# A change to a kernel

A Trainium2 kernel in Tile for eight cores. Each change is traced through the code before it is run; then its result is given, and at the end why.

## The inputs

From the reference program:

~~~python
D_MODEL = 1024
BATCH = 1
SEQ = 256
DEPTH = 2
GRID_W = 64
CTX_LEN = 256
BLOCK_Q = 128
RET_CHUNK = 128
ROPE_THETA = 10000.0
EPS = 1e-6
RET_HEADS = 8
RET_HEAD_DIM = 64
GQA_HEADS = 8
GQA_KV_HEADS = 2
GQA_HEAD_DIM = 64
GQA_GROUP = GQA_HEADS // GQA_KV_HEADS
MLA_HEADS = 8
MLA_Q_RANK = 384
MLA_KV_RANK = 256
MLA_NOPE = 64
MLA_ROPE = 32
MLA_V = 64
FFN_DIM = 2816
N_EXPERTS = 8
TOP_K = 2
EXPERT_DIM = 3584
RET_W = RET_HEADS * RET_HEAD_DIM
GQA_QW = GQA_HEADS * GQA_HEAD_DIM
GQA_KW = GQA_KV_HEADS * GQA_HEAD_DIM
L0_WIDTHS = (RET_W, RET_W, RET_W, RET_W, GQA_QW, GQA_KW, GQA_KW)
L0_IN = sum(L0_WIDTHS)
L0_SPLITS = tuple(int(v) for v in np.cumsum(L0_WIDTHS)[:-1])
L1_WIDTHS = (MLA_Q_RANK, MLA_KV_RANK, MLA_ROPE)
L1_IN = sum(L1_WIDTHS)
L1_SPLITS = tuple(int(v) for v in np.cumsum(L1_WIDTHS)[:-1])
kernel_name = "hybrid_retention_gqa_mla_moe_dit"
~~~

The reference program's inputs, by name, type and shape, before any split over the cores:

~~~text
x: bfloat16 [1, 256, 1024]
c: bfloat16 [1, 1024]
ctx: bfloat16 [1, 256, 1024]
c_ctx: bfloat16 [1024]
l0_ada_w: bfloat16 [1024, 6144]
l0_ada_b: bfloat16 [6144]
l0_norm1_g: bfloat16 [1024]
l0_norm2_g: bfloat16 [1024]
l0_w_in: bfloat16 [1024, 2816]
l0_ret_log_decay: bfloat16 [2, 8]
l0_q_norm_g: bfloat16 [64]
l0_k_norm_g: bfloat16 [64]
l0_w_out: bfloat16 [1024, 1024]
l0_ffn_w1: bfloat16 [1024, 2816]
l0_ffn_w3: bfloat16 [1024, 2816]
l0_ffn_w2: bfloat16 [2816, 1024]
l1_ada_w: bfloat16 [1024, 6144]
l1_ada_b: bfloat16 [6144]
l1_norm1_g: bfloat16 [1024]
l1_norm2_g: bfloat16 [1024]
l1_w_in: bfloat16 [1024, 672]
l1_q_lora_g: bfloat16 [384]
l1_kv_lora_g: bfloat16 [256]
l1_w_uq: bfloat16 [384, 768]
l1_w_ukv: bfloat16 [256, 1024]
l1_q_nope_g: bfloat16 [64]
l1_q_rope_g: bfloat16 [32]
l1_k_nope_g: bfloat16 [64]
l1_k_rope_g: bfloat16 [32]
l1_w_out: bfloat16 [512, 1024]
l1_router: bfloat16 [1024, 8]
l1_exp_w1: bfloat16 [8, 1024, 3584]
l1_exp_w3: bfloat16 [8, 1024, 3584]
l1_exp_w2: bfloat16 [8, 3584, 1024]
~~~

## The kernel

This version passes the check below. Parts that the changes do not touch are left out, as marked.

~~~python
import numpy as np
import concourse.bass as bass
from concourse import mybir
BF = mybir.dt.bfloat16
F32 = mybir.dt.float32
ACT = mybir.ActivationFunctionType
ALU = mybir.AluOpType
AX = mybir.AxisListType
GROUPS = [list(range(8))]
EPS = 1e-6
NE = 8
AXES = ("core_a", "core_b", "hbm")
DBG = None
def input_shard_spec():
    a = AXES
    return {
        "x": (None, a, None),
        "ctx": (None, a, None),
        "c": (None, a),
        "c_ctx": (a,),
        "l0_ada_w": (a, None),
        "l1_ada_w": (a, None),
        "l0_ffn_w1": (None, a),
        "l0_ffn_w3": (None, a),
        "l0_ffn_w2": (a, None),
        "l1_exp_w1": (None, None, a),
        "l1_exp_w3": (None, None, a),
        "l1_exp_w2": (None, a, None),
    }
def rope_tables(rot_dim):
    n = 256
    row = np.repeat(np.arange(4), 64).astype(np.float32)
    col = np.tile(np.arange(64), 4).astype(np.float32)
    ad = rot_dim // 2
    inv = (10000.0 ** (-np.arange(0, ad, 2, dtype=np.float32) / ad)).astype(np.float32)
    ang = np.concatenate([row[:, None] * inv, col[:, None] * inv], axis=-1)
    return (np.repeat(np.cos(ang), 2, axis=1).astype(np.float32),
            np.repeat(np.sin(ang), 2, axis=1).astype(np.float32))
def kernel(tc, ins, outs):
    nc = tc.nc
    V, S, G, T, SP = nc.vector, nc.scalar, nc.gpsimd, nc.tensor, nc.sync
    out = outs[0][0]
    cb_np, sb_np = rope_tables(64)
    cm_np, sm_np = rope_tables(32)
    cosb = nc.inline_tensor(cb_np, name="cosb")
    sinb = nc.inline_tensor(sb_np, name="sinb")
    csm = nc.inline_tensor(np.concatenate([cm_np, sm_np], axis=1), name="csm")
    ENG = [mybir.EngineType.PE, mybir.EngineType.Activation, mybir.EngineType.DVE]
    pid = SP.partition_id()
    with tc.sbuf_pool(name="sb", bufs=1) as P, \
         tc.psum_pool(name="ps", bufs=1) as PS, \
         tc.manual_schedule(engines={mybir.EngineType.SP}):
        END = {"cc": 0, "xtok": 0, "vst": 0, "lgst": 0, "ada0": 1, "ada1": 1, "wqk": 1, "wtk": 1, "lg": 1, "grow": 1, "tcb": 1, "tsb": 1,
               "tmm": 5, "tkr": 4, "rtr": 6, "wo0": 2, "fw13": 3, "fw2": 3.5, "wi1": 4, "wuq": 5, "wukv": 5, "wo1": 6,
               "ccf": 0, "cth": 0, "ch": 0, "scf": 0, "sc": 2, "vt": 1, "lgn": 4, "paa": 0, "pab": 1, "pac": 2, "pgc": 2, "smc": 2, "pga": 0, "pgb": 1, "sma": 0, "smb": 1,
               "xT": 2, "hf": 0, "h1": 1, "hA": 1, "lgf": 1, "dist": 1, "dA": 1, "dB": 1, "dt1": 1, "dt2": 1, "lg256": 1, "lgn1": 1,
               "tC": 1, "tS": 1, "growf": 5, "rqT": 1, "rkT": 1, "tok": 1, "sg": 1, "qs": 1, "qr": 1, "qn": 1, "qb": 1,
               "aqk": 1, "aqT": 1, "akT": 1, "sdx": 1, "sdc": 1, "cat": 1, "st6": 1, "mv": 1, "gv": 1, "grs": 1, "on": 1,
               "ganm": 1, "gap": 1, "gas": 1, "gar": 1, "oS": 1, "oR": 2, "x1": 4, "h2": 2, "hf2": 2, "hB": 3, "fa": 3.5, "fs": 3.5, "fr": 4,
               "x2": 6, "h3": 4, "hf3": 4, "lss": 4, "junk": 4, "lr": 4, "lat": 4, "kC": 4, "kS": 4, "krn": 4, "latf": 4, "latT": 5, "lA": 5,
               "nq": 5, "qro": 5, "mv1": 5, "nsq": 5, "rsq": 5, "nss": 5, "nr": 5, "gN": 5, "qC": 5, "qS": 5, "qcat": 5, "kn": 5, "qrs": 5,
               "mqT": 5, "mkT": 5, "manm": 5, "map": 5, "mas": 5, "mar": 5, "mo": 5, "moS": 6, "moR": 6, "h4f": 6, "h4": 6}
        CAP = 207 * 1024
        st = [0]
        placed = []
        ESTART = [3, 3, 3, 4, 5, 6, 7.1, 7.2]
        ESLOT = [0, 1, 2, 3, 4, 5, 0, 1]
        EBYTES = 7168 + 7168 + 8192
        for e in range(NE):
            placed.append((CAP - EBYTES * (ESLOT[e] + 1), EBYTES, ESTART[e], 7 + 0.1 * e))
        def sb(shape, dt, name, end=None):
            n = 2 if dt == BF else 4
            for x in shape[1:]:
                n *= x
            n = (n + 31) // 32 * 32
            a, b = st[0], END.get(name, 8) if end is None else end
            busy = sorted((o, m) for o, m, c, d in placed if c <= b and a <= d)
            if b <= 2:
                off = CAP - n
                for o, m in sorted(busy, key=lambda t: -(t[0] + t[1])):
                    if o < off + n and off < o + m:
                        off = o - n
                off = off // 32 * 32
            else:
                off = 0
                for o, m in busy:
                    if o < off + n and off < o + m:
                        off = o + m
            if not (0 <= off and off + n <= CAP): print("FAIL", name, n, a, b, [x for x in sorted(placed) if x[2] <= b and a <= x[3]])
            assert 0 <= off and off + n <= CAP, (name, off, n)
            placed.append((off, n, a, b))
            return P.tile(shape, dt, name=name, tag=name, offset=off)
        nt_ = [0]
        def tmp(shape, dt, name):
            nt_[0] += 1
            return sb(shape, dt, f"{name}_{nt_[0]}", end=st[0])
        bcount = [0]
        brange = [0, 8]
        def bank(dt=F32, at=None, n=1):
            if at is None:
                at = brange[0] + bcount[0] % (brange[1] - brange[0])
                bcount[0] += 1
            return PS.tile([128, n * (512 if dt == F32 else 1024)], dt, name=f"bank{at}", tag=f"bank{at}_{n}", offset=2048 * at)
        def dbg(name, ap):
            if DBG is not None:
                d = nc.dram_tensor("dbg_" + name, list(ap.shape), ap.dtype)
                nc.gpsimd.dma_start(out=d[:], in_=ap)
                DBG.append("dbg_" + name)
        def after(tile_elem, src_elem, eng=None):
            (eng or G).tensor_copy(tile_elem, src_elem)
        cc = sb([128, 2], BF, "cc")
        SP.dma_start(out=cc[:, 0:1], in_=ins["c"][0].unsqueeze(1))
        S.dma_start(out=cc[:, 1:2], in_=ins["c_ctx"][:].unsqueeze(1))
        ada0 = sb([128, 6144], BF, "ada0")
        SP.dma_start(out=ada0[:, 0:2048], in_=ins["l0_ada_w"][:, 0:2048])
        xtok = sb([64, 1024], BF, "xtok")
        SP.dma_start(out=xtok[0:32, :], in_=ins["x"][0])
        SP.dma_start(out=xtok[32:64, :], in_=ins["ctx"][0])
        lg = sb([128, 2], BF, "lg")
        for i in range(2):
            SP.dma_start(out=lg[:, i:i + 1],
                         in_=ins["l0_ret_log_decay"][i:i + 1, bass.ds(pid, 1)].broadcast_to([128, 1]))
        vst = sb([128, 128], BF, "vst")
        SP.dma_start(out=vst[0:48, :], in_=ins["l0_ada_b"].rearrange("(a p) -> a p", p=128))
        SP.dma_start(out=vst[48:96, :], in_=ins["l1_ada_b"].rearrange("(a p) -> a p", p=128))
        for i, k in enumerate(("l0_norm1_g", "l0_norm2_g", "l1_norm1_g", "l1_norm2_g")):
            SP.dma_start(out=vst[96 + 8 * i:104 + 8 * i, :], in_=ins[k].rearrange("(a p) -> a p", p=128))
        lgst = sb([5, 128], BF, "lgst")
        SP.dma_start(out=lgst[0:3, :], in_=ins["l1_q_lora_g"].rearrange("(a p) -> a p", p=128))
        SP.dma_start(out=lgst[3:5, :], in_=ins["l1_kv_lora_g"].rearrange("(a p) -> a p", p=128))
        wqk = sb([128, 8, 128], BF, "wqk")
        wtk = sb([128, 8, 320], BF, "wtk")
        grow = sb([128, 320], BF, "grow")
        tcb = sb([128, 2, 64], F32, "tcb")
        tsb = sb([128, 2, 64], F32, "tsb")
        tmm = sb([128, 2, 64], F32, "tmm")
        tkr = sb([64, 64], F32, "tkr")
        rtr = sb([128, 8, 8], BF, "rtr")
        goff = {}
        def head_loads(dep):
            after(wqk[0:1, 0, 0:1], dep)
            win = ins["l0_w_in"].rearrange("(k p) n -> p k n", p=128)
# ... lines 143 to 165 left out
        V.memset(one1[:], 1.0)
        zer = sb([128, 512], BF, "zer", end=6)
        V.memset(zer[:], 0.0)
        triU = sb([128, 128], BF, "triU")
        G.affine_select(out=triU[:], in_=one1[:], pattern=[[1, 128]], compare_op=ALU.is_gt, fill=0.0, base=0, channel_multiplier=-1)
# ... lines 171 to 175 left out
        iot = sb([128, 512], mybir.dt.float16, "iot")
        G.iota(iot[:], pattern=[[1, 512]], base=1, channel_multiplier=0, allow_small_or_imprecise_dtypes=True)
        onesd = sb([128, 128], BF, "onesd", end=6)
        V.memset(onesd[:], 1.0 / 1024)
        I32 = mybir.dt.int32
        def rsqrt(dst, src):
            shp = list(src.shape)
            yi = tmp(shp, I32, "yi")
            V.tensor_scalar(yi[:], src.bitcast(I32), -0.5, float(0x5f375a86), op0=ALU.mult, op1=ALU.add)
            y = yi[:].bitcast(F32)
            t = tmp(shp, F32, "yt")
            for i in range(2):
                V.tensor_tensor(out=t[:], in0=y, in1=y, op=ALU.mult)
                V.scalar_tensor_tensor(t[:], t[:], -0.5, src, op0=ALU.mult, op1=ALU.mult)
                V.scalar_tensor_tensor(dst if i == 1 else y, t[:], 1.5, y, op0=ALU.add, op1=ALU.mult)
# ... lines 191 to 209 left out
        def ada_part(rhs, psum, w, j0, j1):
            for j in range(j0, j1):
                T.matmul(psum[:, 4 * (j - j0):4 * (j - j0) + 4], lhsT=w[:, j * 128:(j + 1) * 128],
                         rhs=rhs[:].rearrange("p z t -> p (z t)"), start=True, stop=True)
        def allgather(dst, src, pattern):
            with tc.collective(replica_groups=GROUPS, shared_outs=[dst], sems=1) as cc_:
                (recv,) = cc_.sems
                n = cc_.remote_dma_broadcast_einops(dst, src, remote_sem=recv, repeat=pattern)
                cc_.wait_inc(recv, n, acquire=[dst])
        def alltoall(dst, src, pattern):
            with tc.collective(replica_groups=GROUPS, shared_outs=[dst], sems=1) as cc_:
                (recv,) = cc_.sems
                n = cc_.remote_dma_broadcast_einops(dst, src, remote_sem=recv, rearrange=pattern)
                cc_.wait_inc(recv, n, acquire=[dst])
        def warm_pe(n, src, at):
            wz = tmp([128, 128], BF, "wz")
            G.memset(wz[:], 0.0)
            after(wz[0:1, 0:1], src)
            pb = bank(at=at)
            for _ in range(n):
                T.matmul(pb[:], lhsT=wz[:], rhs=zer[:], start=True, stop=True)
        mod = [sb([128, 48, 2], F32, "mod0"), sb([128, 48, 2], F32, "mod1")]
        W = {}
        def weight_loads(dep):
# ... lines 234 to 254 left out
            W.update(wo0=wo0, fw1=fw1, fw3=fw3, fw2=fw2, wi1=wi1, wuq=wuq, wukv=wukv)
        def ada_exchange(parts, tag, rhs, fin=True):
            ncol = sum(2 * (p[3] - p[2]) for p in parts)
            pa = sb([128, ncol], F32, "pa" + tag)
            off = 0
            for ip, (l, w, j0, j1) in enumerate(parts):
                pb = bank(at=None if fin else 5 + ip)
                n = 2 * (j1 - j0)
                ada_part(rhs if fin else rhs[ip], pb, w, j0, j1)
                V.tensor_reduce(pa[:, off:off + n].rearrange("p (j t) -> p j t", t=2),
                                pb[:, 0:2 * n].rearrange("p (j z t) -> p j t z", z=2, t=2), axis=AX.X, op=ALU.add)
                off += n
            pg = sb([128, 8, ncol], F32, "pg" + tag)
            W["pg" + tag] = pg
# ... lines 269 to 271 left out
            def finish():
                sm = sb([128, ncol], F32, "sm" + tag)
                V.tensor_reduce(sm[:], pg[:].rearrange("p r f -> p f r"), axis=AX.X, op=ALU.add)
                off = 0
                for (l, w, j0, j1) in parts:
                    n = j1 - j0
                    V.tensor_tensor(out=mod[l][:, j0:j1, :], in0=sm[:, off:off + 2 * n].rearrange("p (j t) -> p j t", t=2),
                                    in1=vt[:, 48 * l + j0:48 * l + j1].unsqueeze(2).broadcast_to([128, n, 2]), op=ALU.add)
                    off += 2 * n
            if not fin:
                return finish
            finish()
        ada_exchange([(0, ada0, 0, 16)], "a", sc)
        gsc = [[sb([128, 8, 2], F32, f"gsc{l}{i}") for i in range(2)] for l in range(2)]
        def mk_gain(l, i):
            j = 8 + 24 * i
            V.scalar_tensor_tensor(gsc[l][i][:], mod[l][:, j:j + 8, :], 1.0,
                                   vt[:, 96 + 16 * l + 8 * i:104 + 16 * l + 8 * i].unsqueeze(2).broadcast_to([128, 8, 2]),
                                   op0=ALU.add, op1=ALU.mult)
# ... lines 291 to 296 left out
        def split(hi, lo, src):
            S.copy(hi, src)
            V.tensor_tensor(out=lo, in0=src, in1=hi, op=ALU.subtract)
        def norm_mod(dst, src, l, i, nt, tg, gain_first=True, pm=None):
            if pm is None:
                sq = tmp([128, 8, nt], BF, "sq" + tg)
                S.activation(sq[:], src, ACT.Square)
                pm = bank()
                for k in range(8):
                    T.matmul(pm[:, 0:nt], lhsT=onesd[:], rhs=sq[:, k, :], start=(k == 0), stop=(k == 7))
            ms = tmp([128, nt], F32, "ms" + tg)
            V.tensor_scalar(ms[:], pm[:, 0:nt], EPS, None, op0=ALU.add)
            r = tmp([128, nt], F32, "r" + tg)
            rsqrt(r[:], ms[:])
            xg = tmp([128, 8, nt], F32, "xg" + tg)
            s0 = mod[l][:, 24 * i:24 * i + 8, :]
            g0 = gsc[l][i][:]
            if nt == 64:
                v4 = lambda a: a.rearrange("p k (a t) -> p k a t", a=2)
                bc = lambda a: a.unsqueeze(3).broadcast_to([128, 8, 2, 32])
            else:
                v4 = lambda a: a
                bc = lambda a: a[:, :, 0:1].broadcast_to([128, 8, 32])
            rb = r[:].unsqueeze(1).broadcast_to([128, 8, nt])
            if gain_first:
                G.tensor_tensor(out=v4(xg[:]), in0=v4(src), in1=bc(g0), op=ALU.mult)
                V.tensor_tensor(out=xg[:], in0=xg[:], in1=rb, op=ALU.mult)
            else:
                V.tensor_tensor(out=xg[:], in0=src, in1=rb, op=ALU.mult)
                V.tensor_tensor(out=v4(xg[:]), in0=v4(xg[:]), in1=bc(g0), op=ALU.mult)
            V.tensor_tensor(out=v4(dst), in0=v4(xg[:]), in1=bc(s0), op=ALU.add)
        def residual(dst, psum, prev, gate, nt, sq, pm, k0, k1, kb=0):
            d, p, g = dst[:, k0:k1, :], psum[:, nt * (k0 - kb):nt * (k1 - kb)], gate[:, k0:k1]
            if nt == 64:
                V.tensor_tensor(out=d.rearrange("p k (a t) -> p k a t", a=2), in0=p.rearrange("p (k a t) -> p k a t", a=2, t=32), in1=g, op=ALU.mult)
            else:
                V.tensor_tensor(out=d, in0=p.rearrange("p (k t) -> p k t", t=nt), in1=g, op=ALU.mult)
            V.tensor_tensor(out=d, in0=d, in1=prev[:, k0:k1, :], op=ALU.add)
            S.activation(sq[:, k0:k1, :], d, ACT.Square)
            if pm is not None:
                for k in range(k0, k1):
                    T.matmul(pm[:, 0:nt], lhsT=onesd[:], rhs=sq[:, k, :], start=(k == 0), stop=(k == 7))
        hf = sb([128, 8, 64], F32, "hf")
        h1 = sb([128, 2, 8, 64], BF, "h1")
        warm_pe(11, gsc[0][0][0:1, 0, 0:1], 7)
        norm_mod(hf[:], xT[:], 0, 0, 64, "a", False)
        dbg("h1", hf[:])
        split(h1[:, 0], h1[:, 1], hf[:])
        ada1 = sb([128, 6144], BF, "ada1")
        hA = sb([128, 2, 8, 2, 8, 32], BF, "hA")
        with tc.collective(replica_groups=GROUPS, shared_outs=[hA[:]], sems=4) as cc_:
            for a in range(2):
                for z in range(2):
                    n = cc_.remote_dma_broadcast_einops(hA[:, z, :, a], h1[:, z, :, 32 * a:32 * a + 32], remote_sem=cc_.sems[2 * z + a],
                                                        repeat="R p k t -> S p k R t")
            after(ada0[0:1, 2048:2049], h1[0:1, 1, 7, 63:64])
            SP.dma_start(out=ada0[:, 2048:6144], in_=ins["l0_ada_w"][:, 2048:6144])
            after(ada1[0:1, 0:1], h1[0:1, 1, 7, 63:64])
            SP.dma_start(out=ada1[:], in_=ins["l1_ada_w"][:])
            for a in range(2):
                for z in range(2):
                    cc_.wait_inc(cc_.sems[2 * z + a], n, acquire=[hA[:, z, :, a]])
        st[0] = 1
        sc2 = sb([128, 2, 2], BF, "sc2", end=1)
        def late_ada(dep):
            after(sc2[0:1, 0, 0:1], dep, V)
            V.tensor_copy(sc2[:], sc[:])
            return ada_exchange([(0, ada0, 16, 48)], "b", [sc2], fin=False)
        lgf = sb([128, 2], F32, "lgf")
        V.tensor_copy(lgf[:], lg[:])
        dist = sb([128, 2, 256], F32, "dist")
        after(dist[0:1, 0, 0:1], h1[0:1, 1, 7, 63:64])
        G.iota(dist[:], pattern=[[-128, 2], [1, 256]], base=0, channel_multiplier=-1,
               allow_small_or_imprecise_dtypes=True)
        dA = sb([128, 2, 256], F32, "dA")
        dB = sb([128, 2, 256], F32, "dB")
        t1 = sb([128, 2, 256], F32, "dt1")
        t2 = sb([128, 2, 256], F32, "dt2")
        lg256 = sb([128, 2], F32, "lg256")
        V.tensor_scalar(lg256[:], lgf[:], 256.0, None, op0=ALU.mult)
        lgn1 = sb([128, 1], F32, "lgn1")
# ... lines 378 to 392 left out
        growf = sb([128, 320], F32, "growf")
        after(growf[0:1, 0:1], h1[0:1, 1, 7, 63:64])
        V.tensor_copy(growf[:], grow[:])
        V.tensor_scalar(growf[:, 0:64], growf[:, 0:64], 0.125, None, op0=ALU.mult)
# ... lines 397 to 401 left out
        def tok_lhs(hall, z, k, i):
            return hall[:, z, k].rearrange("p a r t -> p (a r t)")[:, 128 * i:128 * i + 128]
        ZK = [(z, k) for z in range(2) for k in range(8)]
# ... lines 405 to 417 left out
        def scale_rows(i0, i1):
            c = slice(2 * i0, 2 * i1)
            V.tensor_scalar(qs[:, c], qs[:, c], EPS, None, op0=ALU.add)
            rsqrt(qr[:, c], qs[:, c])
            V.tensor_tensor(out=aqk[:, i0:i1], in0=rp[:, i0:i1],
                            in1=qr[:, c].rearrange("p (i z) -> p i z", z=2).unsqueeze(3).broadcast_to([128, i1 - i0, 2, 64]), op=ALU.mult)
            for i in range(i0, i1):
                T.transpose(pq[:, i * 128:(i + 1) * 128], aqk[:, i].rearrange("p z d -> p (z d)"), idf[:])
            t = slice(128 * i0, 128 * i1)
            V.tensor_copy(aqT[:, t], pq[0:64, t])
            S.copy(akT[:, t], pq[64:128, t])
# ... lines 429 to 460 left out
        def attend(qT, kT, vtile, nq, keys, oname, dt):
# ... lines 462 to 464 left out
            for i in range(nq):
                lo, hi = keys(i)
                pS = bank()
                T.matmul(pS[:, 0:128 * (hi - lo)], lhsT=qT(i), rhs=kT[:, 128 * lo:128 * hi], start=True, stop=True)
                V.tensor_reduce(nms[:, i:i + 1], pS[:, 0:128 * (hi - lo)], axis=AX.X, op=ALU.max, negate=True)
                S.activation(prob[:, i, 0:128 * (hi - lo)], pS[:, 0:128 * (hi - lo)], ACT.Exp, bias=nms[:, i:i + 1],
                             accum_out=sums[:, i:i + 1])
# ... lines 472 to 499 left out
        def gscore(i, at):
            lo, hi = lohi(i)
            w = 128 * (hi - lo)
            pS = bank(at=at)
            T.matmul(pS[:, 0:w], lhsT=aqT[:, 128 * i:128 * i + 128], rhs=akT[:, 128 * lo:128 * hi], start=True, stop=True)
            V.tensor_reduce(nms[:, i:i + 1], pS[:, 0:w], axis=AX.X, op=ALU.max, negate=True)
            S.activation(prob[:, i, 0:w], pS[:, 0:w], ACT.Exp, bias=nms[:, i:i + 1], accum_out=sums[:, i:i + 1])
        def rscore_c(m, at):
            pB = bank(at=at)
            T.matmul(pB[:], lhsT=rkT[:, 256 + 128 * m:384 + 128 * m], rhs=rqT[:], start=True, stop=True)
            V.tensor_tensor(out=sdc[:, m, 0:256], in0=pB[:, 0:256], in1=dB[:, m, :], op=ALU.mult)
            V.tensor_tensor(out=sdc[:, m, 256:512], in0=pB[:, 256:512], in1=dA[:, m, :], op=ALU.mult)
        with tc.manual_schedule(engines={mybir.EngineType.SP, mybir.EngineType.PE, mybir.EngineType.DVE, mybir.EngineType.Activation}):
            pw_ = bank(at=7)
            for _ in range(5):
                T.matmul(pw_[:], lhsT=zer[:, 0:128], rhs=zer[:], start=True, stop=True)
            gscore(0, 1)
            pA = bank(at=0)
            for m in range(2):
                T.matmul(pA[:, 256 * m:256 * m + 256], lhsT=rkT[:, 128 * m:128 * m + 128], rhs=rqT[:, 0:256], start=True, stop=True)
            V.tensor_tensor(out=sdx[:].rearrange("p m n -> p (m n)"), in0=pA[:], in1=dA[:].rearrange("p m n -> p (m n)"), op=ALU.mult)
            rscore_c(0, 2)
# ... lines 522 to 526 left out
            for i in range(4):
# ... lines 528 to 530 left out
                blocks += [(sdc[:, m, 128 * i:128 * i + 128], rv[:, 2 + m, :]) for m in range(2)]
                for b_, (l, r) in enumerate(blocks):
                    T.matmul(po[:, 64 * i:64 * i + 64], lhsT=l, rhs=r, start=(b_ == 0), stop=(b_ == len(blocks) - 1))
            for i in range(4):
                lo, hi = lohi(i)
# ... lines 536 to 551 left out
            on = sb([128, 4, 64], F32, "on")
# ... lines 553 to 572 left out
        EW = []
        def load_expert(dep):
            e = len(EW)
            o = CAP - EBYTES * (ESLOT[e] + 1)
            w1 = P.tile([128, 8, 448], BF, name=f"ew1_{e}", tag=f"ew1_{e}", offset=o)
            w3 = P.tile([128, 8, 448], BF, name=f"ew3_{e}", tag=f"ew3_{e}", offset=o + 7168)
            w2 = P.tile([128, 4, 1024], BF, name=f"ew2_{e}", tag=f"ew2_{e}", offset=o + 14336)
            EW.append((w1, w3, w2))
            if dep is not None:
                after(w1[0:1, 0, 0:1], dep)
            SP.dma_start(out=w1[:], in_=ins["l1_exp_w1"][e].rearrange("(k p) n -> p k n", p=128))
            SP.dma_start(out=w3[:], in_=ins["l1_exp_w3"][e].rearrange("(k p) n -> p k n", p=128))
            SP.dma_start(out=w2[:, 0:3, :], in_=ins["l1_exp_w2"][e][0:384, :].rearrange("(k p) n -> p k n", p=128))
            SP.dma_start(out=w2[:, 3, :], in_=ins["l1_exp_w2"][e][320:448, :])
        st[0] = 2
        def gate_bc(l, j, nt):
            g = mod[l][:, 8 * j:8 * j + 8, :]
            if nt == 64:
                return g.unsqueeze(3).broadcast_to([128, 8, 2, 32])
            return g[:, :, 0:1].broadcast_to([128, 8, 32])
# ... lines 593 to 601 left out
        FT = ((0, 128), (128, 128), (256, 96))
# ... lines 603 to 605 left out
        with tc.manual_schedule(engines={mybir.EngineType.SP, mybir.EngineType.PE, mybir.EngineType.DVE, mybir.EngineType.Activation}):
# ... lines 607 to 615 left out
            for j in range(8):
                for r in range(8):
                    for z in range(2):
                        T.matmul(pw[j // 4][:, 64 * (j % 4):64 * (j % 4) + 64], lhsT=wo0[:, r, 128 * j:128 * j + 128], rhs=oR[:, z, r, :],
                                 start=(r == 0 and z == 0), stop=(r == 7 and z == 1))
            for p in range(2):
                kk = slice(4 * p, 4 * p + 4)
# ... lines 623 to 678 left out
        for f, (f0, fn) in enumerate(FT):
            p1 = bank()
            p3 = bank()
            for u in range(2):
                for z in range(2):
                    for pp_, fw in ((p1, fw1), (p3, fw3)):
                        for k in range(4):
                            T.matmul(pp_[0:fn, :], lhsT=fw[:, 4 * u + k, f0:f0 + fn], rhs=hB[u][z][:, :, k, :],
                                     start=(u == 0 and z == 0 and k == 0), stop=(u == 1 and z == 1 and k == 3))
            t1_ = tmp([128, 512], F32, "ft1")
            t3_ = tmp([128, 512], F32, "ft3")
# ... lines 690 to 704 left out
        fr = [sb([128, 8, 2, 2, 64], BF, f"fr{p}", end=4) for p in range(4)]
        x2 = sb([128, 8, 64], F32, "x2")
        fl3 = lambda a: a.rearrange("p r z k t -> p r (z k t)")
        with tc.collective(replica_groups=GROUPS, shared_outs=[f[:] for f in fr], sems=4) as cc_:
            for p in range(4):
                for j in (2 * p, 2 * p + 1):
                    pf = bank(at=4 + j % 4)
                    for f, fn in enumerate((128, 128, 96)):
                        for z in range(2):
                            T.matmul(pf[:], lhsT=fw2[0:fn, f, 128 * j:128 * j + 128], rhs=fa[0:fn, z, f, :],
                                     start=(f == 0 and z == 0), stop=(f == 2 and z == 1))
                    split(fs[p][:, :, 0, j % 2, :], fs[p][:, :, 1, j % 2, :], pf[:].rearrange("p (s t) -> p s t", t=64))
                n = cc_.remote_dma_broadcast_einops(fl3(fr[p][:]), fl3(fs[p][:]), remote_sem=cc_.sems[p], rearrange="R p S f -> S p R f")
# ... lines 718 to 720 left out
        sq2 = sb([128, 8, 64], BF, "sq2", end=4)
        xg2 = sb([128, 8, 64], F32, "xgl", end=4)
        h3 = sb([128, 2, 8, 64], BF, "h3", end=4)
        pl1 = bank(at=4)
        pl2 = bank(at=5)
        def piece_sum(p):
            pz = bank(at=p)
            for r in range(8):
                for z in range(2):
                    T.matmul(pz[:, 0:128], lhsT=ident[:], rhs=fr[p][:, r, z].rearrange("p k t -> p (k t)"),
                             start=(r == 0 and z == 0), stop=(r == 7 and z == 1))
            k = slice(2 * p, 2 * p + 2)
            gb = gsc[1][0][:, k, :].unsqueeze(3).broadcast_to([128, 2, 2, 32])
            residual(x2, pz, x1, gate_bc(0, 5, 64), 64, sq2, None, 2 * p, 2 * p + 2, 2 * p)
            V.tensor_tensor(out=v4(xg2[:, k]), in0=v4(x2[:, k]), in1=gb, op=ALU.mult)
            split(h3[:, 0, k, :], h3[:, 1, k, :], xg2[:, k])
        def piece_front(p):
            for k in (2 * p, 2 * p + 1):
                for z in range(2):
                    T.matmul(pl1[0:64, 0:384], lhsT=h3[:, z, k, :], rhs=wi1[:, k, 0:384], start=(k == 0 and z == 0), stop=(k == 7 and z == 1))
                    T.matmul(pl2[0:64, 0:288], lhsT=h3[:, z, k, :], rhs=wi1[:, k, 384:672], start=(k == 0 and z == 0), stop=(k == 7 and z == 1))
        with tc.manual_schedule(engines={mybir.EngineType.SP, mybir.EngineType.PE}):
            piece_sum(0)
            for p in range(1, 4):
                piece_sum(p)
                piece_front(p - 1)
            pm3 = bank(at=6)
            for k in range(8):
                T.matmul(pm3[0:64, 0:1], lhsT=sq2[:, k, :], rhs=onesd[:, 0:1], start=(k == 0), stop=(k == 7))
            piece_front(3)
        ms3 = sb([64, 1], F32, "ms3", end=4)
        V.tensor_scalar(ms3[:], pm3[0:64, 0:1], EPS, None, op0=ALU.add)
        r3 = sb([64, 1], F32, "r3", end=4)
        rsqrt(r3[:], ms3[:])
        dbg("x2", x2[:])
        st[0] = 4
        wo1 = sb([128, 4, 1024], BF, "wo1")
        load_expert(fr[3][0:1, 0, 0, 0, 0:1])
        after(wo1[0:1, 0, 0:1], fr[3][0:1, 0, 0, 0, 0:1])
        SP.dma_start(out=wo1[:], in_=ins["l1_w_out"].rearrange("(r p) n -> p r n", p=128))
        with tc.manual_schedule(engines={mybir.EngineType.SP, mybir.EngineType.PE, mybir.EngineType.DVE, mybir.EngineType.Activation}):
            u3 = sb([64, 672], F32, "u3", end=4)
            V.scalar_tensor_tensor(u3[:, 0:384], pl1[0:64, 0:384], r3[:], sWb[:, 0:384], op0=ALU.mult, op1=ALU.add)
            V.scalar_tensor_tensor(u3[:, 384:672], pl2[0:64, 0:288], r3[:], sWb[:, 384:672], op0=ALU.mult, op1=ALU.add)
            rtf = sb([128, 8, 8], F32, "rtf", end=6)
            G.tensor_copy(rtf[:], rtr[:])
            s4b = sb([128, 8, 32], F32, "s4b", end=4)
            after(s4b[0:1, 0, 0:1], r3[0:1, 0:1])
            G.tensor_copy(s4b[:], mod[1][:, 24:32, 0:1].broadcast_to([128, 8, 32]))
            psr = bank(at=3)
            for k in range(8):
                T.matmul(psr[0:32, 0:8], lhsT=s4b[:, k, :], rhs=rtf[:, k, :], start=(k == 0), stop=(k == 7))
            ps4 = [bank(at=h) for h in range(2)]
            for k in range(8):
                T.transpose(ps4[k // 4][0:32, 128 * (k % 4):128 * (k % 4) + 128], s4b[:, k, :], idf[:])
            lss = sb([64, 3], F32, "lss")
            junk = sb([64, 384], BF, "junk")
            S.activation(junk[:, 0:384], u3[:, 0:384], ACT.Square, scale=384.0 ** -0.5, accum_out=lss[:, 0:1])
            S.activation(junk[:, 0:256], u3[:, 384:640], ACT.Square, scale=256.0 ** -0.5, accum_out=lss[:, 1:2])
            S.activation(junk[:, 0:32], u3[:, 640:672], ACT.Square, scale=32.0 ** -0.5, accum_out=lss[:, 2:3])
            V.tensor_scalar(lss[:], lss[:], EPS, None, op0=ALU.add)
            lr = sb([64, 3], F32, "lr")
            rsqrt(lr[:], lss[:])
            lat = sb([64, 768], F32, "lat")
            V.memset(lat[:, 640:768], 0.0)
            V.tensor_scalar(lat[:, 0:384], u3[:, 0:384], lr[:, 0:1], None, op0=ALU.mult)
            S.mul(lat[:, 384:640], u3[:, 384:640], lr[:, 1:2])
            kC = sb([64, 32], F32, "kC")
            kS = sb([64, 32], F32, "kS")
# ... lines 790 to 839 left out
        for i in range(4):
            for z in range(2):
                for k in range(2):
                    T.matmul(pkv[:, 128 * i:128 * i + 128], lhsT=fl(lA[:, z, k])[:, 128 * i:128 * i + 128], rhs=wukv[:, k, :],
                             start=(k == 0 and z == 0), stop=(k == 1 and z == 1))
        pq1 = bank()
        for i in range(2):
            for z in range(2):
                for k in range(3):
                    T.matmul(pq1[:, 96 * i:96 * i + 96], lhsT=lQ[:, z, k].rearrange("p r t -> p (r t)")[:, 128 * i:128 * i + 128],
                             rhs=wuq[:, k, :], start=(k == 0 and z == 0), stop=(k == 2 and z == 1))
        nq = sb([128, 6, 64], F32, "nq")
        qro = sb([128, 2, 32], F32, "qro")
# ... lines 853 to 886 left out
        V.tensor_tensor(out=qro[:], in0=qro[:], in1=nr[:, 6:8].unsqueeze(2).broadcast_to([128, 2, 32]), op=ALU.mult)
        qrs = sb([128, 2, 32], F32, "qrs")
        V.tensor_tensor(out=qrs[:], in0=qro[:], in1=qS[:], op=ALU.mult)
        V.tensor_tensor(out=qro[:], in0=qro[:], in1=qC[:], op=ALU.mult)
        e2 = lambda a, e: a.rearrange("p i (d e) -> p i d e", e=2)[:, :, :, e]
        V.tensor_tensor(out=e2(qcat[:, :, 64:96], 0), in0=e2(qro[:], 0), in1=e2(qrs[:], 1), op=ALU.subtract)
        V.tensor_tensor(out=e2(qcat[:, :, 64:96], 1), in0=e2(qro[:], 1), in1=e2(qrs[:], 0), op=ALU.add)
        pqt = bank()
        for i in range(2):
            T.transpose(pqt[0:96, 128 * i:128 * i + 128], qcat[:, i, :], idf[:])
        pkt = bank()
        for i in range(4):
            T.transpose(pkt[0:64, 128 * i:128 * i + 128], kn[:, i, :], idf[:])
        mqT = sb([96, 256], F32, "mqT")
        V.tensor_copy(mqT[:], pqt[0:96, 0:256])
        mkT = sb([96, 512], F32, "mkT")
        S.copy(mkT[0:64, :], pkt[0:64, 0:512])
        G.tensor_tensor(out=mkT[64:96, :], in0=fl(lK[64:96, 0]), in1=fl(lK[64:96, 1]), op=ALU.add)
        pO1, rs1 = attend(lambda i: mqT[:, 128 * i:128 * i + 128], mkT, mv1, 2, lambda i: (0, 4), "ma", BF)
        mo = sb([128, 2, 2, 64], BF, "mo")
        V.tensor_tensor(out=mo[:], in0=pO1[:, 0:128].rearrange("p (i d) -> p i d", d=64).unsqueeze(2).broadcast_to([128, 2, 2, 64]),
                        in1=rs1[:].unsqueeze(2).unsqueeze(3).broadcast_to([128, 2, 2, 64]), op=ALU.mult)
        pmo = bank(BF)
        for i in range(2):
            T.transpose(pmo[:, 128 * i:128 * i + 128], mo[:, i].rearrange("p u d -> p (u d)"), ident[:])
        moS = sb([128, 8, 32], BF, "moS")
        V.tensor_copy(moS[:], pmo[:, 0:256].rearrange("p (s t) -> p s t", t=32))
        st[0] = 6
        moR = sb([128, 8, 32], BF, "moR")
        alltoall(moR[:], moS[:], "R p S f -> S p R f")
        load_expert(moR[0:1, 0, 0:1])
        x3 = sb([128, 8, 32], F32, "x3", end=6)
        sq3 = sb([128, 8, 32], BF, "sq3", end=6)
        xg4 = sb([128, 8, 32], F32, "xg4_", end=6)
        pm4 = bank()
        with tc.manual_schedule(engines={mybir.EngineType.SP, mybir.EngineType.PE, mybir.EngineType.DVE, mybir.EngineType.Activation}):
            mc = sb([128, 4, 32], BF, "mc", end=6)
            for u, cp in ((0, V.tensor_copy), (1, S.copy)):
                cp(mc[64 * u:64 * u + 64], moR[64 * u:64 * u + 64].rearrange("p (m u) t -> p m u t", u=2)[:, :, u])
            for j in range(8):
                if j % 4 == 0:
                    pw1 = bank()
                for r in range(4):
                    T.matmul(pw1[:, 32 * (j % 4):32 * (j % 4) + 32], lhsT=wo1[:, r, 128 * j:128 * j + 128], rhs=mc[:, r, :],
                             start=(r == 0), stop=(r == 3))
                if j % 4 == 3:
                    kk = slice(j - 3, j + 1)
                    residual(x3, pw1, x2[:, :, 0:32], gate_bc(1, 2, 32), 32, sq3, None, j - 3, j + 1, j - 3)
                    V.tensor_tensor(out=xg4[:, kk], in0=x3[:, kk], in1=gsc[1][1][:, kk, 0:1].broadcast_to([128, 4, 32]), op=ALU.mult)
            for k in range(8):
                T.matmul(pm4[0:32, 0:1], lhsT=sq3[:, k, :], rhs=onesd[:, 0:1], start=(k == 0), stop=(k == 7))
            dbg("x3", x3[:])
            ms4 = sb([32, 1], F32, "ms4", end=6)
            V.tensor_scalar(ms4[:], pm4[0:32, 0:1], EPS, None, op0=ALU.add)
            r4 = sb([32, 1], F32, "r4", end=6)
            rsqrt(r4[:], ms4[:])
            plg = bank()
            for k in range(8):
                T.matmul(plg[0:32, 0:8], lhsT=xg4[:, k, :], rhs=rtf[:, k, :], start=(k == 0), stop=(k == 7))
            ptk = bank(at=2, n=2)
            for k in range(8):
                T.transpose(ptk[0:32, 128 * k:128 * k + 128], xg4[:, k, :], idf[:])
            lgt = sb([32, 8], F32, "lgt")
            V.scalar_tensor_tensor(lgt[:], plg[0:32, 0:8], r4[:], sRb[:], op0=ALU.mult, op1=ALU.add)
            mx8 = sb([32, 8], F32, "mx8")
            ix8 = sb([32, 8], mybir.dt.uint32, "ix8")
            V.max_with_indices(mx8[:], ix8[:], lgt[:])
            ixf = sb([32, 2], F32, "ixf")
            V.tensor_copy(ixf[:], ix8[:, 0:2])
            io8 = sb([32, 8], F32, "io8")
            G.iota(io8[:], pattern=[[1, 8]], base=0, channel_multiplier=0, allow_small_or_imprecise_dtypes=True)
            dm = sb([32, 1], F32, "dm")
            V.tensor_tensor(out=dm[:], in0=mx8[:, 1:2], in1=mx8[:, 0:1], op=ALU.subtract)
            w2_ = sb([32, 2], F32, "w2_")
            S.activation(w2_[:, 1:2], dm[:], ACT.Exp)
            V.tensor_scalar(w2_[:, 0:1], w2_[:, 1:2], 1.0, None, op0=ALU.add)
            V.reciprocal(w2_[:, 0:1], w2_[:, 0:1])
            V.tensor_tensor(out=w2_[:, 1:2], in0=w2_[:, 1:2], in1=w2_[:, 0:1], op=ALU.mult)
            ga = sb([32, 2, 8], F32, "ga")
            for z in range(2):
                V.tensor_scalar(ga[:, z, :], io8[:], ixf[:, z:z + 1], w2_[:, z:z + 1], op0=ALU.is_equal, op1=ALU.mult)
            gm = sb([32, 2, 8], F32, "gm", end=6)
            V.tensor_tensor(out=gm[:, 0, :], in0=ga[:, 0, :], in1=ga[:, 1, :], op=ALU.add)
            mk2 = sb([32, 8], F32, "mk2", end=6)
            V.tensor_scalar(mk2[:], io8[:], ixf[:, 0:1], None, op0=ALU.is_equal)
            V.scalar_tensor_tensor(gm[:, 1, :], io8[:], ixf[:, 1:2], mk2[:], op0=ALU.is_equal, op1=ALU.add)
            warm = sb([32, 1], F32, "warm", end=6)
            S.activation(warm[:], dm[:], ACT.Silu)
        hK = sb([32, 1024], BF, "hK", end=6)
        after(hK[0:1, 0:1], gm[0:1, 0, 0:1])
        V.scalar_tensor_tensor(hK[:], ptk[0:32, :], r4[:], s4r[:], op0=ALU.mult, op1=ALU.add)
        gA = sb([128, 2, 2, 8], F32, "gA", end=7.3)
        hT = sb([128, 2, 1024], BF, "hT", end=7)
        with tc.collective(replica_groups=GROUPS, shared_outs=[gA[:], hT[:]], sems=4) as cc_:
            for z in range(2):
                n = cc_.remote_dma_broadcast_einops(gA[:, z].rearrange("p a e -> p (a e)"),
                                                    gm[16 * z:16 * z + 16].rearrange("p a e -> p (a e)"), remote_sem=cc_.sems[z],
                                                    repeat="R p f -> S (R p) f")
            for z in range(2):
                n = cc_.remote_dma_broadcast_einops(hT[:, z, :], hK[16 * z:16 * z + 16, :], remote_sem=cc_.sems[2 + z],
                                                    repeat="R p f -> S (R p) f")
            for z in range(2):
                cc_.wait_inc(cc_.sems[z], n, acquire=[gA[:, z]])
            for z in range(2):
                cc_.wait_inc(cc_.sems[2 + z], n, acquire=[hT[:, z, :]])
        pu = [bank(at=f) for f in range(4)]
        pgy = [bank(at=4, n=2), bank(at=6, n=2)]
        for b_ in pu:
            T.matmul(b_[:], lhsT=zer[:, 0:128], rhs=zer[:], start=True, stop=True)
        for b_ in pgy:
            for h in range(2):
                T.matmul(b_[:, 512 * h:512 * h + 512], lhsT=zer[:, 0:128], rhs=zer[:], start=True, stop=True)
        xs = sb([128, 8, 33], F32, "xs", end=6)
        G.tensor_copy(xs[:, :, 0:32], x3[:])
        G.tensor_copy(xs[:, :, 32:33], mod[1][:, 40:48, 0:1])
        x3r = sb([128, 8, 33], F32, "x3r", end=6)
        alltoall(x3r[:], xs[:], "R p S f -> S p R f")
        x3z = sb([128, 3, 128], F32, "x3z", end=7.3)
        for z in range(2):
            G.tensor_copy(x3z[:, z].rearrange("p (r t) -> p r t", t=32), x3r[:, 4 * z:4 * z + 4, 0:32])
        G.tensor_copy(x3z[:, 2], x3r[:, 0, 32:33].broadcast_to([128, 128]))
        brange[:] = [4, 8]
        st[0] = 7
        mkb = sb([128, 2, 8], BF, "mkb", end=7)
        V.tensor_copy(mkb[:], gA[:, :, 1, :])
        pps, pps2, pc8, poff = pu
        for z in range(2):
            T.matmul(pc8[0:8, 0:1], lhsT=mkb[:, z, :], rhs=one1[:, 0:1], start=(z == 0), stop=(z == 1))
        cntB = sb([8, 128], BF, "cntB", end=7)
        V.tensor_copy(cntB[:], pc8[0:8, 0:1].broadcast_to([8, 128]))
        T.matmul(pps[:, 0:16], lhsT=triU[:], rhs=mkb[:].rearrange("p z e -> p (z e)"), start=True, stop=False, skip_group_check=True)
        T.matmul(pps[:, 8:16], lhsT=one1[:], rhs=mkb[:, 0, :], start=False, stop=False, skip_group_check=True)
        T.matmul(pps2[:, 0:16], lhsT=triU[:], rhs=mkb[:].rearrange("p z e -> p (z e)"), start=True, stop=False, skip_group_check=True)
        T.matmul(pps2[:, 8:16], lhsT=one1[:], rhs=mkb[:, 0, :], start=False, stop=True, skip_group_check=True)
        T.matmul(pps[:, 0:16], lhsT=cntB[:], rhs=triE[:, 0:2, :].rearrange("p z e -> p (z e)"), start=False, stop=True, skip_group_check=True)
        T.matmul(poff[0:1, 0:16], lhsT=cntB[:, 0:1], rhs=triE[:, 1:3, :].rearrange("p z e -> p (z e)"), start=True, stop=True)
        oi = sb([1, 16], I32, "oi", end=7)
        V.tensor_copy(oi[:, 0:8], poff[0:1, 0:8])
        V.tensor_scalar(oi[:, 8:16], poff[0:1, 8:16], 1.0, None, op0=ALU.max)
        pm1 = sb([128, 2, 8], F32, "pm1", end=7.3)
        V.scalar_tensor_tensor(pm1[:], pps[:, 0:16].rearrange("p (z e) -> p z e", z=2), 1.0, gA[:, :, 1, :], op0=ALU.add, op1=ALU.mult)
        s1 = sb([128, 2], F32, "s1_", end=7.3)
        s2 = sb([128, 2], F32, "s2_", end=7.3)
        V.tensor_reduce(s2[:], pm1[:], axis=AX.X, op=ALU.max)
        V.tensor_reduce(s1[:], pm1[:], axis=AX.X, op=ALU.add)
        V.tensor_tensor(out=s1[:], in0=s1[:], in1=s2[:], op=ALU.subtract)
# ... lines 1033 to 1042 left out
        def gather(e):
# ... lines 1044 to 1049 left out
            xe = sb([128, 2, 4, 256], BF, f"xg{e}", end=7 + 0.1 * e)
            xg.append(xe)
            for h in range(2):
                pg = pgy[h]
                for k in range(4):
                    for z in range(2):
# ... lines 1056 to 1065 left out
        SGT = sb([128, 4, 256], BF, "SGT")
        x3T = sb([128, 3, 128], F32, "x3T")
        def gate_matrix():
# ... lines 1069 to 1076 left out
            SG = sb([128, 2, 512], BF, "SG", end=7.3)
# ... lines 1078 to 1081 left out
            G.tensor_tensor(out=SG[:], in0=SG[:], in1=SGb[:], op=ALU.add)
            pst = pu[3][:].bitcast(BF)
            for q in range(4):
                for z in range(2):
# ... lines 1086 to 1089 left out
            for z in range(3):
                T.transpose(pu[2][:, 128 * z:128 * z + 128], x3z[:, z], idf[:])
            V.tensor_copy(x3T[:].rearrange("p z f -> p (z f)"), pu[2][:, 0:384])
        py = pgy
        ys = [sb([128, 4, 768], BF, f"ys{i}") for i in range(2)]
        th = [sb([128, 256], BF, f"eth{i}", end=7.9) for i in range(4)]
# ... lines 1096 to 1098 left out
        def sreg(e):
            return T.shape_register(e)
        def up(e):
            w1, w3, w2 = EW[e]
            for f in range(4):
                c = (0, 128, 256, 320)[f]
                lo = 64 if f == 3 else 0
                for z, w in ((0, w1), (1, w3)):
                    for k in range(8):
                        T.matmul(pu[f][:, 256 * z:256 * z + 256].shape_from_register(sreg(e)), lhsT=w[:, k, c:c + 128],
                                 rhs=xg[e][:, k // 4, k % 4, :].shape_from_register(sreg(e)), start=(k == 0), stop=(k == 7))
                S.activation(th[f][lo:128, :], pu[f][lo:128, 0:256], ACT.Silu)
                V.tensor_tensor(out=ea[e % 2][lo:128, f, :], in0=th[f][lo:128, :], in1=pu[f][lo:128, 256:512], op=ALU.mult)
        def down(e):
            w1, w3, w2 = EW[e]
            for k in range(8):
                c = 256 * (k % 4)
                for f in range(4):
                    T.matmul(py[k // 4][:, c:c + 256].shape_from_register(sreg(e)), lhsT=w2[:, f, 128 * k:128 * k + 128],
                             rhs=ea[e % 2][:, f, :].shape_from_register(sreg(e)), start=(f == 0), stop=(f == 3))
            S.copy(ys[0][:, :, bass.ds(offs[e], 256)], py[0][:].rearrange("p (k s) -> p k s", k=4))
            V.tensor_copy(ys[1][:, :, bass.ds(offs[e], 256)], py[1][:].rearrange("p (k s) -> p k s", k=4))
            st[0] = 7 + 0.1 * (e + 1)
            if len(EW) < NE:
                load_expert(None)
# ... lines 1124 to 1176 left out
~~~

## The check

Each version is built for the chip and then run in the instruction-level simulator with its race detector on. The run must end, and the outputs must be finite and agree with the reference within bounds. A version can fail by a data race, a semaphore race, a deadlock, NaN or inf, wrong values, a read of memory that it has not written, or a refusal by the build. The simulator fills memory that was never written with NaN and refuses most reads of bytes that still belong to an earlier tile. Tile gives a tile its slot at its first write; tiles of one tag take their slots in the order in which the code first writes them, while other ready work may be reordered; a deadlock over slots is found when the kernel is built.

## Change 1, to the kernel above

~~~diff
--- before.py
+++ after.py
@@ -991,11 +991,6 @@
                 cc_.wait_inc(cc_.sems[2 + z], n, acquire=[hT[:, z, :]])
         pu = [bank(at=f) for f in range(4)]
         pgy = [bank(at=4, n=2), bank(at=6, n=2)]
-        for b_ in pu:
-            T.matmul(b_[:], lhsT=zer[:, 0:128], rhs=zer[:], start=True, stop=True)
-        for b_ in pgy:
-            for h in range(2):
-                T.matmul(b_[:, 512 * h:512 * h + 512], lhsT=zer[:, 0:128], rhs=zer[:], start=True, stop=True)
         xs = sb([128, 8, 33], F32, "xs", end=6)
         G.tensor_copy(xs[:, :, 0:32], x3[:])
         G.tensor_copy(xs[:, :, 32:33], mod[1][:, 40:48, 0:1])
~~~

### Trace

1. The single hunk removes two loops. The first issued one `T.matmul(b_[:], lhsT=zer[:, 0:128], rhs=zer[:], start=True, stop=True)` into each of the four `pu` tiles (PSUM banks 0-3, 512 fp32 columns). The second issued two such matmuls into each of the two `pgy` tiles (banks 4-5 and 6-7, 1024 columns). No semaphore, tag or shape changes; `pu` and `pgy` are still created.

2. Effect of the removed writes: `zer` is memset to 0.0, so the six tiles became zero in all 128 partitions and all columns, eight banks in total. They were also the first writes to these tiles, the point at which each tile takes its slot. That point now moves to the next writer of each tile.

3. New first writers of `pu`, from `pps, pps2, pc8, poff = pu`:
   - `pc8` (bank 2): `pc8[0:8, 0:1]`.
   - `pps` (bank 0): `pps[:, 0:16]`, started with `start=True`.
   - `pps2` (bank 1): `pps2[:, 0:16]`, likewise.
   - `poff` (bank 3): `poff[0:1, 0:16]`.

   Is the routing arithmetic harmed? The Trainium skill's PSUM page says a first matmul clears has-written bits over its bank and quadrants and overwrites its own columns. Each of these groups opens with `start=True`, so the zeros were not an addend. The printed reads `pc8[0:8, 0:1]`, `poff[0:1, 0:16]` and `pps[:, 0:16]` stay inside what was written. This part closes.

4. Other use of `pu`: `gate_matrix` transposes into `pu[2]` in three 128-column pieces and copies `pu[2][:, 0:384]`, all written. It views `pu[3]` as BF for `pst`; those lines are partly left out, so how much of `pu[3]` they fill is not settled. No printed line outside the expert code fills `pu[0]` or `pu[1]` past column 16.

5. Expert loop, `up(e)`: the matmul output is `pu[f][:, 256 * z:256 * z + 256].shape_from_register(sreg(e))`, and the moving operand carries the same register shape. The number of columns written is thus a run-time value. `oi[:, 8:16]` is built from `poff` with `op0=ALU.max` against 1.0, a count of at least one per expert. The lines loading the register are left out, but the counts come from `cntB`, the tokens routed to each expert.

6. Sizes: 256 tokens (two z halves of 128 partitions) with two choices each give 512 assignments over 8 experts, 64 on average. All experts at 256 would need 2048 assignments, so at least six experts must fall below 256. At a count of 64, `up` writes columns 0..63 and 256..319 of each `pu[f]`.

7. The reads have a fixed width: `S.activation(th[f][lo:128, :], pu[f][lo:128, 0:256], ACT.Silu)` and then `in1=pu[f][lo:128, 256:512]`. With count 64, columns 64..255 and 320..511 are read without a write by this expert. Does any earlier write to the same tile cover them? For `pu[0]`, the printed writes cover only columns 0..15. The removed matmul was the line that covered the rest.

8. What do those bytes hold? Bank 0 was used earlier by other tiles, for instance `ps4 = [bank(at=h) for h in range(2)]` and `piece_sum`'s `bank(at=p)`. The bytes of the new `pu[0]` that nobody rewrites still belong to an earlier tile, and the simulator refuses such a read. Never-written bytes would hold NaN instead.

9. The `pgy` side: `down(e)` writes `py[k // 4][:, c:c + 256].shape_from_register(sreg(e))` and reads `py[0][:]` and `py[1][:]` whole, 1024 columns. The same gap appears in each 256-column group. `gather` uses `pg = pgy[h]` before that; its writes and copy are left out, so it is not settled whether it meets the gap first or covers these banks.

10. Order and sharing: could removal expose a race on banks 2-3 against `ptk = bank(at=2, n=2)`, which `hK` reads? The dependence of a new tile on the overlapping old one moves to the new first writer, `pc8` or `poff`. Tile still generates that wait, since slot release covers all accessors. No handwritten semaphore leaves with the loops. `zer` merely loses late readers.

11. Weighing: building is not visibly affected, and the routing matmuls stay correct. The reads in `up` (and `down`) go past the register-shaped writes, and the printed lines show no remaining cover for `pu[0]` and `pu[1]`. The counts guarantee a short expert on every schedule. A refused read of stale bytes is expected before any wrong value could reach an output, whether in `gather` or in `up(0)`.

Verdict before the run: it reads memory that it has not written, or goes out of bounds (chance of passing: 7 in 100).

### Result

The version read memory that it had not written, or went out of bounds.

~~~text
concourse.bass_interp.WorkerFailure: Worker process crashed during simulation: 1 (exit code 1), 2 (exit code 1), 3 (exit code 1), 4 (exit code 1), 5 (exit code 1), 6 (exit code 1), 7 (exit code 1), 8 (exit code 1)
Worker 1 raised RuntimeError: Attempt to read data for psum tensor bank0_1900 (id: 77) accessed memory that's potentially conflicting with
- bank0_1719 (line 103, id: 67)
(The other workers' errors are in this exception's `raised`, and on stderr.)
~~~

## Trying a fix

Steps 7 and 8 found it: `bank0_1900` (id 77) is likely `pu[0]`, read by `up(0)`, and `bank0_1719` (line 103, id 67) an earlier bank-0 tile. A repair can cover the full width before `up` and, by step 9, `down`; vector memsets avoid restoring PE work.

~~~diff
--- before.py
+++ after.py
@@ -992,4 +992,6 @@
         pu = [bank(at=f) for f in range(4)]
         pgy = [bank(at=4, n=2), bank(at=6, n=2)]
+        for b_ in pu + pgy:
+            V.memset(b_[:], 0.0)
         xs = sb([128, 8, 33], F32, "xs", end=6)
         G.tensor_copy(xs[:, :, 0:32], x3[:])
~~~

Each memset writes all partitions and columns of its tile, so the fixed-width reads meet owned, finite bytes. The zero matmuls stay removed. Vector writes leave the written-bits alone, but the printed groups open with `start=True`, and a seed of zero gives the same sum either way. The new risks are waits on tiles in banks 0 to 7, which Tile generates, and a memset spanning two banks. No SBUF space is added, so a pass is likely. Chance of passing: 90 in 100.

The patched version passed the check.

The pass confirms that filling `pu` and `pgy` with zeros is enough in the simulator; the patched version was not run on a chip. It cures the fault: the fixed-width reads meet defined values. It gives up part of the change, since the zero fill returns, now as six vector memsets. No run tested the `pgy` memsets alone, so their need is not proven. Reads cut to each expert's count would be another place to mend.

## Why change 1 failed

The rule comes from the stated check and the message: most reads are refused where their bytes still belong to an earlier tile. A register-shaped write gives the new tile only the columns of the present count, while the reads in `up` take 256 columns per half. Before the change, the zero matmuls had already written every column of all eight banks, so the tails were defined whatever the counts. The message names neither `pu[0]` nor the reading instruction. The patch writes bank 0 only through `pu[0]`, and it passes, so the reported tile is `pu[0]`. That the read stands in `up` follows from the printed lines; the lines that load the shape register are left out.

On a chip nothing would refuse the read; the tails would hold old bank contents. The Trainium skill's PSUM page says data persists. Whether those columns reach an output depends on lines left out, so harm is unclear and not run.

The trace in hindsight. The forecast before the run of the change was right. Steps 5 to 7 decided it, and their counts hold: at least six experts must fall below 256, since three at 256 would need 768 of the 512 assignments.

The short expert that step 11 counts on does not alone give the fault, though: a first expert with 256 tokens would write every column of `pu[f]` for the later ones, so it is the first expert that must be short. Step 8 named earlier users of bank 0 only as instances; the message does not give the earlier tile's name in the code.

The result settles step 9's doubt in part: the reported tile is in bank 0, so worker 1, the only one whose error is printed, reported no `pgy` read first. The patched version fills `pu` and `pgy` together, so its pass does not tell whether `pgy` had a gap of its own. The coverage of `pu[3]` in step 4 stays open too, since `gate_matrix` is partly left out.

To carry over. When a full-tile initialising write is removed, compare the partitions and columns of every later read of that tile with what the remaining writers before it cover, above all where the writes take their shape from a register and the reads are fixed.
